# A change to a kernel

A Trainium2 kernel in raw Bass. Each change is traced through the code before it is run; then its result is given, and at the end why.

## The inputs

From the reference program:

~~~python
D_MODEL = 1024
BATCH = 1
SEQ = 256
DEPTH = 2
GRID_W = 64
CTX_LEN = 256
HEAD_DIM = 64
ROPE_THETA = 10000.0
NORM_EPS = 1e-6
NEG_INF = -1e30
SWA_HEADS = 8
SWA_KV_HEADS = 2
WINDOW = 128
BLOCK = 128
RWKV_HEADS = 8
RWKV_WIDTH = RWKV_HEADS * HEAD_DIM
DECAY_LORA = 64
AAA_LORA = 64
GATE_LORA = 128
RWKV_GN_EPS = 64e-5
DIFF_HEADS = 4
DIFF_V_DIM = 2 * HEAD_DIM
DIFF_SUBLN_EPS = 1e-5
N_BRANCHES = 3
D_FF = 2816
N_EXPERTS = 8
TOP_K = 2
D_FF_EXPERT = 3584
MOE_BLOCK = 128
N_DENSE = (DEPTH + 1) // 2
N_MOE = DEPTH // 2
SWA_Q = SWA_HEADS * HEAD_DIM
SWA_KV = SWA_KV_HEADS * HEAD_DIM
RWKV_SPLITS = (RWKV_WIDTH, RWKV_WIDTH, RWKV_WIDTH, DECAY_LORA, DECAY_LORA, AAA_LORA, AAA_LORA, GATE_LORA)
RWKV_COLS = 3 * RWKV_WIDTH + 2 * DECAY_LORA + 2 * AAA_LORA + GATE_LORA
DIFF_QK = DIFF_HEADS * 2 * HEAD_DIM
DIFF_V = DIFF_HEADS * DIFF_V_DIM
IN_SPLITS = (SWA_Q, SWA_KV, SWA_KV, RWKV_COLS, DIFF_QK, DIFF_QK, DIFF_V, N_BRANCHES * D_MODEL)
~~~

The reference program's inputs, by name, type and shape:

~~~text
x: float32 [1, 256, 1024]
c: float32 [1, 1024]
ctx: float32 [1, 256, 1024]
c_ctx: float32 [1024]
ada_w: float32 [2, 1024, 6144]
ada_b: float32 [2, 6144]
pre_mix_g: float32 [2, 1024]
post_mix_g: float32 [2, 1024]
pre_ffn_g: float32 [2, 1024]
post_ffn_g: float32 [2, 1024]
w_in: float32 [2, 1024, 7296]
swa_sink: float32 [2, 8]
rwkv_mu_prev: float32 [2, 1920]
rwkv_mu_next: float32 [2, 1920]
rwkv_w0: float32 [2, 2, 512]
rwkv_w_up: float32 [2, 2, 64, 512]
rwkv_a0: float32 [2, 2, 512]
rwkv_a_up: float32 [2, 2, 64, 512]
rwkv_g_up: float32 [2, 128, 512]
rwkv_k_k: float32 [2, 512]
rwkv_k_a: float32 [2, 512]
rwkv_r_k: float32 [2, 8, 64]
rwkv_lnx_g: float32 [2, 512]
rwkv_lnx_b: float32 [2, 512]
diff_lambda: float32 [2, 4, 64]
diff_subln_g: float32 [2, 128]
proj_swa: float32 [2, 512, 1024]
proj_rwkv: float32 [2, 512, 1024]
proj_diff: float32 [2, 512, 1024]
w_out: float32 [2, 1024, 1024]
ffn_w_gate: float32 [1, 1024, 2816]
ffn_w_up: float32 [1, 1024, 2816]
ffn_w_down: float32 [1, 2816, 1024]
router_w: float32 [1, 1024, 8]
moe_w_gate: float32 [1, 8, 1024, 3584]
moe_w_up: float32 [1, 8, 1024, 3584]
moe_w_down: float32 [1, 8, 3584, 1024]
~~~

## The kernel

This version passes the check below. Parts that the changes do not touch are left out, as marked.

~~~python
import math
from contextlib import ExitStack
import numpy as np
import concourse.bass as bass
from concourse import mybir
D = 1024
T = 512
SEQ = 256
KT = D // 128
HD = 64
CH = 64
NCH = T // CH
FF = 2816
FT = FF // 128
EF = 3584
# ... lines 16 to 21 left out
RT_TILES = RW_COLS // 128
KAPPA = math.exp(-0.5)
BWD = [3, 2, 1, 0, 7, 6, 5, 4]
# ... lines 25 to 50 left out
    eye = np.eye(128, dtype=f)
    blk = np.kron(np.eye(2), np.full((64, 64), 1 / 64)).astype(f)
# ... lines 53 to 64 left out
    stacked = np.concatenate([masks[0] * low, incl, np.ones((128, 2, 64), f)], 2).reshape(128, -1)
# ... lines 66 to 83 left out
        self.banks, self.full, self.free = banks, full, free
# ... lines 85 to 87 left out
    def start(self, name):
        self.starts[name] = self.made
    def begin(self, name):
        self.taken = self.starts[name]
    def claim(self):
        self.due = max(0, self.made - len(self.banks) + 1)
        return self.banks[self.made % len(self.banks)]
    def done(self, name=None):
        self.made += 1
        self.jobs[name] = self.made
    def take(self):
        self.taken += 1
        return self.banks[(self.taken - 1) % len(self.banks)]
# ... lines 101 to 106 left out
        for n, parts in enumerate(chunks):
# ... lines 108 to 111 left out
    def landed(self):
        return self.sems[self.arrived % len(self.sems)], self.in_count[self.arrived]
    def arrive(self):
        self.arrived += 1
        return self.slots[(self.arrived - 1) % len(self.slots)]
    def release(self, ring):
        self.released.append((ring.full, ring.made))
class Halved:
    def __init__(self, sem, name, K, reuse, copies, raw, weight_sum, half, token_sum, tokens_ready=None):
        self.K, self.reuse, self.copies = K, reuse, copies
        self.raw, self.weight_sum, self.half, self.token_sum = raw, weight_sum, half, token_sum
        self.done, self.copied = sem(name + "_half_products"), sem(name + "_halves_copied")
# ... lines 124 to 132 left out
    def __call__(self, sem, k=1):
        self.n[sem.name] = self.n.get(sem.name, 0) + k
        return self.n[sem.name]
def trunk(nc, io, out):
# ... lines 137 to 142 left out
    with ctx:
        def sb(name, shape, dt=f32):
            return ctx.enter_context(nc.sbuf_tensor(name, shape, dt))
        def sem(name):
            return ctx.enter_context(nc.semaphore(name))
        HT = sb("HT", [128, KT, T])
        AT = sb("AT", [128, KT, T])
        SLOTS, SLOT = 3, 4096
        WR = sb("WR", [128, SLOTS, SLOT])
        YA = sb("YA", [128, 4, T])
        YB = sb("YB", [128, 4, T])
        YC = sb("YC", [128, 4, T])
# ... lines 155 to 160 left out
        muc = sb("muc", [128, RT_TILES])
        cvec = sb("cvec", [128, 32])
        sink8, cv2, cv1, cv3 = cvec[:, 8:16], cvec[:, 16:20], cvec[:, 24:28], cvec[:, 28:32]
        RS = sb("RS", [128, 2, T])
# ... lines 165 to 173 left out
        ar = sb("ar", [128, AR_W])
        def V(l, name, i=None):
            a, w = VEC[name]
            a += l * VEC_L
            return vec[:, a:a + w] if i is None else vec[:, a + i:a + i + 1]
# ... lines 179 to 181 left out
        eye, swap, blk, ones = tb("eye"), tb("swap"), tb("blk"), tb("ones")
        masks = tb("masks").rearrange("p (m d c) -> p m d c", m=8, d=2)
        stacked = tb("stacked").rearrange("p (d c) -> p d c", d=2)
        def area(at, n, w=T):
            return ar[:, at:at + n * w].rearrange("p (n w) -> p n w", n=n)
        Rr, Rk, Rv, Rkk = area(0, 4), area(2048, 4), area(4096, 4), area(6144, 4)
        Ra = ar[:, 8192:12288].rearrange("p (d j t) -> p d j t", d=2, j=4)
        CW = CH + 1
        Rc = ar[:, 12288:12288 + 2 * 4 * NCH * CW].rearrange("p (d j c w) -> p d j c w", d=2, j=4, c=NCH)
        TR0 = 12288 + 2 * 4 * NCH * CW
        HTf = HT[:, :, :].rearrange("p k t -> p (k t)")
        tail = [ar[:, TR0 + i * 512:TR0 + i * 512 + 512] for i in range(8)]
        Sst, bonus_tmp = tail[0], tail[7]
        key_rate = tail[1].rearrange("p (d q w) -> p d q w", d=2, q=4)
        BK = [ar[:, TR0 + 1024:TR0 + 2048].rearrange("p (q w) -> p q w", q=8),
              RS[:, :, :].rearrange("p i t -> p (i t)").rearrange("p (q w) -> p q w", q=8)]
        E1, E2, E3 = tail[6], tail[4], tail[5]
        MV = HTf[:, 0:3072].rearrange("p (b n w) -> p b n w", b=2, n=3)
        LT = HTf[:, 3072:3584]
        CC = ar[:, TR0 + 8 * 512:TR0 + 8 * 512 + 8 * CW].rearrange("p (q w) -> p q w", q=8)
        assert TR0 + 8 * 512 + 8 * CW <= AR_W
        tmpO = [HTf[:, 0:512], HTf[:, 512:1024]]
        thw, wdin, adin, gdin, sgd = tail[0:5]
        thw1, adin1 = HTf[:, 1536:2048], HTf[:, 2048:2560]
# ... lines 206 to 211 stand in the diff
        Kd = area(5120, 4)
        Vt = area(7168, 4, 640)
# ... lines 214 to 238 left out
        CAP, NB = 96, 3
        WIDE = (512, 384)
# ... lines 241 to 275 left out
        A = Ring(banks[0:3], sem("a_full"), sem("a_free"))
        V_ = Ring(banks[3:6], sem("v_full"), sem("v_free"))
        S = Ring(banks[6:8], sem("s_full"), sem("s_free"))
# ... lines 279 to 354 left out
        to_pe_a = sem("act_to_pe")
        to_pe_v = sem("vector_to_pe")
        to_act = sem("vector_to_act")
        lam_in, lam_out = sem("exponent_ready"), sem("exponential_ready")
# ... lines 359 to 365 stand in the diff
        centred, decayed = sem("chunk_centred"), sem("chunk_decayed")
        operands_ready, responses_ready = sem("chunk_operands_ready"), sem("chunk_responses_ready")
        pairs_ready, state_ready = sem("turned_pairs_ready"), sem("state_ready")
        turned_ready = sem("inverse_turned")
        bonus_ready = sem("bonus_ready")
# ... lines 371 to 383 left out
        for l in range(2):
# ... lines 385 to 422 left out
            else:
                for e in range(NE):
                    for s_ in range(2):
                        cols = slice(0, 4 * WIDE[0]) if s_ == 0 else slice(4 * WIDE[0], EF)
# ... lines 427 to 429 left out
                    for s_ in range(2):
                        n = WIDE[s_]
                        rows = io["moe_w_down"][0, e, 4 * WIDE[0] * s_:4 * WIDE[0] * s_ + 4 * n, :]
# ... lines 433 to 439 left out
        W = Stream(chunks, w_in, [WR[:, i, :] for i in range(SLOTS)])
        last = [WR[:, (len(chunks) - i) % SLOTS, :] for i in (3, 2, 1)]
# ... lines 442 to 445 left out
        landed, arrive, release = W.landed, W.arrive, W.release
        def lent_tiles(l):
            x, x2 = [WR[:, i, :] for i in lent[l]]
# ... lines 449 to 455 left out
        C0s = (0, SEQ)
# ... lines 457 to 468 left out
        def by_direction(x, i, width, first=0, count=CH):
# ... lines 470 to 475 stand in the diff
            return engine.tensor_tensor(CC.rearrange("p (d j) w -> p d j w", d=2), by_direction(rows, i, CW, 0, CW),
                                        middle.to_broadcast([128, 2, 4, CW]), ALU.subtract)
        marks = {}
# ... lines 479 to 482 left out
        def _(pe):
            seen = Seen()
            pe.wait_ge(vectors_in, 16)
            def mm(o, lhsT, rhs, first, last):
                return pe.matmul(o, lhsT, rhs, start=first, stop=last)
            def ada_product(l, j, ring=S):
                first = l == 0 and j < 4
                if first:
                    pe.wait_ge(*E.landed())
                    w = E.arrive().rearrange("p (k n) -> p k n", k=KT)
                else:
                    pe.wait_ge(*landed())
                    w = arrive().rearrange("p (k n) -> p k n", k=KT)
                bank = ring.claim()
                pe.wait_ge(ring.free, ring.due)
                for k in range(KT):
                    cols = w[:, k, :].rearrange("p (i g c) -> p g i c", g=4, c=32)
# ... lines 500 to 518 left out
            def squares_summed(name, c0, src, order):
# ... lines 520 to 522 left out
                pe.wait_ge(V_.free, V_.due)
# ... lines 524 to 529 left out
            def pair_summed(name, c0, k0, squares, products, squared, logits=False):
                bank = V_.claim()
                if k0 == 0:
                    pe.wait_ge(sw_ready, seen(sw_ready))
                    pe.wait_ge(V_.free, V_.due)
# ... lines 535 to 580 left out
            def spread(name, c0, i=0):
                pe.wait_ge(diag_ready, seen(diag_ready))
                bank = S.claim()
                pe.wait_ge(S.free, S.due)
# ... lines 585 to 630 left out
            def feature_major(w, n_tiles, c0, ring, tag, src=None, first=False, beside=None):
                for i in range(n_tiles):
                    bank = ring.claim()
                    pe.wait_ge(ring.free, ring.due)
                    for k in range(KT):
                        if first and i == 0:
                            pe.wait_ge(at_ready, seen(at_ready))
                        last = mm(bank[:, c0:T], w[:, k, 128 * i:128 * i + 128], (AT if src is None else src)[:, k, c0:T], k == 0,
                                  k == KT - 1)
                    last.then_inc(ring.full, 1)
                    ring.done((tag, i))
# ... lines 642 to 658 stand in the diff
                three = []
                for i in range(3):
                    three.append(V_.claim())
                    pe.wait_ge(V_.free, V_.due)
                    V_.done(("low", l, i))
# ... lines 664 to 690 stand in the diff
                    through(up[:, 0, cols], (thw, thw1)[d], ("decay", d), j)
# ... lines 692 to 704 stand in the diff
                    last = pe.matmul(pair(bank, q, 1 - h if crossed else h), lhs(q, h), rhs(q, h),
# ... lines 706 to 709 left out
            def recurrence(l):
                PB, UV, X, XT, T1, G = lent_tiles(l)
                def against(i, n):
                    b = i % 2
                    bank = []
                    for h in range(2):
                        bank.append(V_.claim())
                        pe.wait_ge(V_.free, V_.due)
                        V_.done(("against", l, i, n + h))
# ... lines 719 to 726 stand in the diff
                    c = CH * (i if q < 4 else BWD[i])
                    last = mm(pair(right_bank, q, 1 - h), Rv[64 * h:64 * h + 64, q % 4, c:c + CH],
                              eye[64 * h:64 * h + 64, 64 * h:64 * h + 64], True, True)
# ... lines 730 to 742 left out
                def level(i, n, beside=None):
# ... lines 744 to 747 left out
                    if beside == "X":
                        pe.wait_ge(operands_ready, seen(operands_ready))
# ... lines 750 to 753 left out
                    for q in range(8):
                        for h in range(2):
                            ins = mm(pair(level_banks[q // 4], q, 1 - h), pair(LT, q, 1 - h), pair(X[n > 0], q, 1 - h), True, True)
                        if q % 4 == 3:
                            ins.then_inc(S.full, 1)
# ... lines 759 to 782 left out
                def inverse_turned(i):
# ... lines 784 to 786 left out
                    for q, h in hq:
# ... lines 788 to 795 stand in the diff
                    V_.done(("y", l, i))
# ... lines 797 to 803 stand in the diff
                        pe.wait_ge(state_ready, seen(state_ready))
                        for q in range(8):
                            for h in range(2):
                                pe.matmul(pair(right_bank, q, 1 - h), pair(MV[:, i % 2, 0, :], q, h), pair(Sst, q, h),
# ... lines 808 to 813 left out
                def from_values(i):
                    pe.wait_ge(V_.free, V_.jobs[("against", l, i, 7)])
                    last = narrow(right_bank, lambda q, h: PB[:, q, h, 0:64], lambda q, h: UV[:, q, h, :], opened=i > 0,
                                  crossed=True)
                    last.then_inc(A.full, 1)
# ... lines 819 to 825 stand in the diff
                               opened=i > 0).then_inc(V_.full, 1)
                def state(i):
                    bank = V_.claim()
                    pe.wait_ge(V_.free, V_.due)
                    narrow(bank, lambda q, h: PB[:, q, h, 128:192], lambda q, h: UV[:, q, h, :]).then_inc(V_.full, 1)
                    V_.done(("state", l, i))
                def bonus(i):
# ... lines 833 to 839 stand in the diff
                    pe.wait_ge(S.free, S.made)
# ... lines 841 to 845 left out
                pe.wait_ge(*landed())
                w = arrive().rearrange("p (k n) -> p k n", k=KT)
                for j in range(4):
                    bank = V_.claim()
                    pe.wait_ge(V_.free, V_.due)
                    for k in range(KT):
# ... lines 852 to 857 left out
                        last = mm(bank, w[:, k, 128 * j:128 * j + 128], AT[:, k, :], k == 0, k == KT - 1)
                    last.then_inc(V_.full, 1)
                    V_.done(("v", l, j))
                    if j:
# ... lines 862 to 868 stand in the diff
                    if i:
# ... lines 870 to 877 left out
                            bonus(i - 1)
# ... lines 879 to 885 stand in the diff
                    inverse_doubled(i, 3)
                    against(i, 4)
                    level(i, 4, "LT" if i < NCH - 1 else None)
# ... lines 889 to 900 left out
            def group_statistic(l, what, j):
                c0 = C0s[l]
                pe.wait_ge(to_pe_v, seen(to_pe_v))
                ring = V_ if what == "mean" else A
                bank = ring.claim()
                pe.wait_ge(ring.free, ring.due)
# ... lines 907 to 916 left out
            def attention_inputs(l):
                c0 = C0s[l]
                w8 = lambda w, n: w[:, 0:KT * n].rearrange("p (k n) -> p k n", k=KT)
                pe.wait_ge(*landed())
# ... lines 921 to 925 left out
                pe.wait_ge(*landed())
# ... lines 927 to 929 left out
                pe.wait_ge(V_.free, V_.due)
# ... lines 931 to 942 left out
                for n in range(2):
                    pe.wait_ge(*landed())
# ... lines 945 to 1455 left out
        def _(act):
# ... lines 1457 to 1460 left out
            def a(ins, s, wait=False):
                own[s.name] = own.get(s.name, 0) + 1
                ins.then_inc(s, 1)
                if wait:
                    act.wait_ge(s, own[s.name])
            def f(out, in_, func, **k):
                return act.activation(out, in_, func, **k)
            def free(ins, name=None):
                ins.then_inc(A.free, 1)
                if name is not None:
                    marks[name] = A.taken
# ... lines 1472 to 1480 left out
            def shifts(c0, m, tiles=range(KT)):
                for k in tiles:
                    for s in range(c0 // SEQ, 2):
                        act.wait_ge(at_scaled, seen(at_scaled))
                        ins = f(AT[:, k, SEQ * s:SEQ * s + SEQ], AT[:, k, SEQ * s:SEQ * s + SEQ], ACT.Identity,
# ... lines 1486 to 1496 left out
            def halves_copied(h, p, part, between=None):
# ... lines 1498 to 1500 left out
                for n, bank, at in ((1, x, 0), (3, x, 1), (4, z, 2)):
                    act.wait_ge(h.done, 7 * p + n)
                    f(part[:, H * at:H * at + H], bank, ACT.Copy).then_inc(h.copied, 1)
                    if between:
                        between(n)
            def halves_out(h, MO, SQ, part):
                for p in range(4):
# ... lines 1508 to 1514 left out
                    f(MO[:, 2 * p + 1, 0:H], x, ACT.Copy).then_inc(h.copied, 1)
                    f(SQ(2 * p + 1)[:, 0:H], x, ACT.Square).then_inc(h.ready, 1)
            def recurrence_inputs(l):
# ... lines 1518 to 1520 left out
                act.wait_ge(V_.free, V_.jobs[("low", l, 0)])
# ... lines 1522 to 1528 stand in the diff
                    act.wait_ge(A.full, A.taken)
                    if n >= 2:
                        act.wait_ge(scanned, 8 * l + n - 1)
                    free(f(sgt[n % 2], bank[:, :], ACT.Sigmoid, bias=V(l, "w0", n)), ("sg", l, n))
# ... lines 1533 to 1551 stand in the diff
                    act.wait_ge(operands_ready, 8 * l + i)
                x = Ra[:, :, 0, :]
                p, d, t = x.ap[0], x.ap[1], x.ap[2]
                for j in range(4):
                    x = Ra[:, 0, j, CH * i:CH * i + CH]
                    both = bass.AP(x.tensor, x.offset, [list(p), [d[0] + CH * (BWD[i] - i), 2], [1, CH]])
                    f(key_rate[:, :, j, :], both, ACT.Identity, scale=V(l, "k_a", j), bias=cv1[:, j:j + 1])
            def decays(l, i, d):
                if d == 0:
                    act.wait_ge(centred, seen(centred))
                qs = slice(4 * d, 4 * d + 4)
# ... lines 1563 to 1569 stand in the diff
                f(eS[:, i % 4, 0, qs], Rc[:, d, :, c, 32], ACT.Exp, scale=-KAPPA)
                a(f(eS[:, i % 4, 1, qs], CC[:, qs, CH if d == 0 else 0], ACT.Exp, scale=-KAPPA), decayed)
            def recurrence(l):
                PB, UV, X, XT, T1, G = lent_tiles(l)
# ... lines 1574 to 1611 left out
            def attention_inputs(l):
                c0 = C0s[l]
                for n, (dst, c) in enumerate([(Qs[:, j, :], c0) for j in range(4)] + [(Ks[:, 0, :], 0)] +
                                             [(Qd[:, j, :], c0) for j in range(4)] +
                                             [(Kd[:, j, :], 0) for j in range(4)]):
                    if n >= (5, 9)[l]:
# ... lines 1618 to 1620 left out
                        else:
                            act.wait_ge(qk.done, 7 * p + 7)
                            f(dst[:, 0:H], qk.banks[p][0][:, 0:H], ACT.Copy).then_inc(qk.copied, 1)
# ... lines 1624 to 1804 left out
        def _(dve):
# ... lines 1806 to 1808 left out
            def v(ins, s=None, wait=True):
                s = s or chain[0]
                own[s.name] = own.get(s.name, 0) + 1
                ins.then_inc(s, 1)
                if wait:
                    dve.wait_ge(s, own[s.name])
            def vf(ins, wait=True):
                ins.then_inc(V_.free, 1)
                if wait:
                    dve.wait_ge(V_.free, V_.taken)
# ... lines 1819 to 1830 left out
            def ada_turned(l, j, ring=S):
                bank = ring.take()
                dve.wait_ge(ring.full, ring.taken)
                TT(mods[:, 4 * j:4 * j + 4, :], columns_turned(l, j, bank),
                   V(l, "ada_b")[:, 4 * j:4 * j + 4].unsqueeze(2).to_broadcast([128, 4, 2]), ALU.add).then_inc(ring.free, 1)
# ... lines 1836 to 2020 left out
            def select(e):
                for b in range(2):
                    r = rt[:, b, :]
                    ins = TS(Psel[:, e % 2, b, :], tb("iota")[:, 0:CAP], r[:, 56 + e:57 + e], r[:, 16 + e:17 + e],
                             ALU.is_equal, ALU.mult)
                    v(ins, chain[0] if b == 0 else to_pe_v, wait=False)
# ... lines 2027 to 2058 left out
            def halves_joined(h, p, which, old, MO, part):
# ... lines 2060 to 2062 left out
                v(TT(HM[which][:, f2, b], old[:, f2, b], MO[:, f2, b], ALU.mult), wait=False)
                if p + h.reuse < 4:
# ... lines 2065 to 2078 stand in the diff
                if n == 13:
# ... lines 2080 to 2085 stand in the diff
                v(TT(muc[:, :], V(l, "mu_p"), V(l, "mu_n"), ALU.add))
                v(TS(muc[:, :], muc[:, :], -1.0, 1.0, ALU.mult, ALU.add))
                v(dve.memset(thw[64:128, :], 0.0), wait=False)
                v(dve.memset(YA[:, :, :], 0.0), wait=False)
                if l:
                    dve.wait_ge(spilled, 16)
# ... lines 2092 to 2097 stand in the diff
                    d, j = n // 4, n % 4
                    dve.wait_ge(A.free, marks[("sg", l, n)])
                    sg = sgt[n % 2]
                    for c in range(NCH):
                        lo, hi = CH * c, CH * c + CH
                        if d == 0:
                            o, i_ = Rc[:, d, j, c, 1:CW], sg[:, lo:hi]
                        else:
# ... lines 2106 to 2140 stand in the diff
            def both(x, i):
                c0, c1 = i, BWD[i]
                end = c1 + (1 if c1 > c0 else -1)
                return x.rearrange("p j (c w) -> p c j w", c=NCH)[:, c0:(end if end >= 0 else None):c1 - c0, :, :]
            def per_q(x):
                return x.rearrange("p (q w) -> p q w", q=8)
            def per_d(x):
                return x.rearrange("p (d j) w -> p d j w", d=2)
            def rates_in(l, i):
                dve.wait_ge(decayed, seen(decayed, 2))
                b = i % 2
                v(TT(per_d(BK[b][:, :, 0:64]), both(Rkk, i), by_direction(Ra, i, CH), ALU.mult), wait=False)
# ... lines 2153 to 2156 left out
            def updates(l, i):
                b = i % 2
                for d in range(2):
                    qs = slice(4 * d, 4 * d + 4)
                    v(STT(per_q(MV[:, b, 0, :])[:, qs, :], Rkk[:, :, tokens(i, d)], -1.0, per_q(E2)[:, qs, :], ALU.mult,
                          ALU.mult), wait=False)
            def operands_scaled(l, i):
                b = i % 2
                scaled = BK[b].rearrange("p q (n w) -> p q n w", n=2)
# ... lines 2166 to 2173 stand in the diff
                def dq(x):
                    return x.rearrange("p (d q w) -> p d q w", d=2, q=4)
                def mk(m):
                    return masks[:, m, :, :].unsqueeze(2).to_broadcast([128, 2, 4, CH])
# ... lines 2178 to 2181 left out
                def masked(i, n):
                    for d in range(2):
                        bank = level_banks[d]
                        TT(dq(T1[i % 2])[:, d], step_product(bank)[:, d],
                           masks[:, M_LEVEL + 1 + n, d, :].unsqueeze(1).to_broadcast([128, 4, CH]), ALU.mult).then_inc(S.free, 1)
# ... lines 2187 to 2193 left out
                def kept(i, n0, n1):
                    for n in range(n0, n1):
# ... lines 2196 to 2203 stand in the diff
                    for d in range(2):
                        c = tokens(i, d)
                        ins = TT(YA[:, :, c], bank[:, 256 * d:256 * d + 256].rearrange("p (q w) -> p q w", q=4),
                                 YA[:, :, c], ALU.add)
                    ins.then_inc(V_.free, 1)
                def state(i):
                    e = eS[:, i % 4, 1, :]
                    v(TT(e, e, eS[:, (i + 1) % 4, 0, :], ALU.mult))
                    scale = e.unsqueeze(2).to_broadcast([128, 8, CH])
                    bank = V_.take()
                    dve.wait_ge(V_.full, V_.taken)
                    if i == 0:
                        v(TT(per_q(Sst), per_q(bank[:, :]), scale, ALU.mult), state_ready)
                        dve.sem_inc(V_.free, 1)
                    else:
# ... lines 2219 to 2225 stand in the diff
                        v(dve.tensor_copy(per_q(MV[rows, b, 2, :]), eye[rows, rows].unsqueeze(1).to_broadcast([64, 8, CH])),
                          wait=b == 0)
# ... lines 2228 to 2237 left out
                v(centre_of(dve, 1), centred, wait=False)
# ... lines 2239 to 2248 left out
                for i in range(NCH):
                    if i:
# ... lines 2251 to 2256 left out
                        masked(i, 1)
                        if i < NCH - 1:
# ... lines 2259 to 2268 stand in the diff
                    else:
                        state(i - 1)
# ... lines 2271 to 2284 left out
            def recurrence_output(l):
# ... lines 2286 to 2293 left out
                v(TT(t[:, 2], AT[:, 4:8, H:T], AT[:, 0:4, H:T], ALU.subtract), input_sums_ready, wait=False)
                v(TT(t[:, 3], AT[:, 4:8, 0:H], t[:, 1], ALU.subtract), input_sums_ready, wait=False)
# ... lines 2296 to 2303 left out
                for j in range(4):
                    y = YA[:, j, c0:T]
                    dve.wait_ge(A.free, marks[("gnroot", l, j)])
# ... lines 2307 to 2311 left out
            def attention_inputs(l):
                bank = V_.take()
                dve.wait_ge(V_.full, V_.taken)
                vf(dve.tensor_copy(Vt[:, :, 0:128], bank[:, :].rearrange("p (b n) -> p b n", b=4)), wait=False)
# ... lines 2316 to 2600 left out
            def experts(p, A, V_, S):
# ... lines 2602 to 2633 left out
                def multiplied(e, s_):
                    gate, up = (A, V_) if e % 2 == 0 else (V_, A)
                    for t in range(NB):
# ... lines 2637 to 2639 left out
                        TT(x, x, bank[:, 0:WIDE[s_]], ALU.mult).then_inc(up.free, 1)
                def hidden_turned(e, s_):
                    up = (V_, A)[e % 2]
                    for t in range(NB):
                        dve.wait_ge(up.free, up.jobs[("up", p, e, s_, t)])
# ... lines 2645 to 2676 left out
        def _(pool):
            ptt = pool.tensor_tensor
            own = {}
            def step(ins, s=pool_step):
                own[s.name] = own.get(s.name, 0) + 1
# ... lines 2682 to 2694 stand in the diff
                for i in range(NCH):
# ... lines 2696 to 2706 stand in the diff
            pool.dma_start(RES[:, :, :], xt).then_inc(reloaded, 16)
            pool.wait_ge(h_ready, 2 * KT)
            pool.dma_start(spill.rearrange("(k p) t -> p k t", p=128), HT[:, :, SEQ:T]).then_inc(spilled, 16)
# ... lines 2710 to 2712 left out
            pool.dma_start(RES[:, :, SEQ:T], spill.rearrange("(k p) t -> p k t", p=128)).then_inc(reloaded, 16)
        @block.sync
        def _(sp):
# ... lines 2716 to 2758 left out
            for i in range(4):
                k = slice(2 * i, 2 * i + 2)
                sp.wait_ge(h_ready, 3 * KT + 2 * i + 2)
                sp.dma_start(out.rearrange("(k p) t -> p k t", p=128)[:, k, :], HT[:, k, SEQ:T]).then_inc(stored, 16)
# ... lines 2763 to 2768 left out
    cols = lambda x: np.asarray(x, f).reshape(-1, 128).T
# ... lines 2770 to 2787 left out
def kernel(**inputs):
# ... lines 2789 to 2792 left out
    io = {n: nc.dram_tensor("in_" + n, a.shape, mybir.dt.float32, kind="ExternalInput").ap() for n, a in arrays.items()}
# ... lines 2794 to 2797 left out
~~~

## The check

Each version is built for the chip and then run in the instruction-level simulator with its race detector on. The run must end, and the outputs must be finite and agree with the reference within bounds. A version can fail by a data race, a semaphore race, a deadlock, NaN or inf, wrong values, a read of memory that it has not written, or a refusal by the build. The simulator fills memory that was never written with NaN and refuses most reads of bytes that still belong to an earlier tile.

## Change 1, to the kernel above

~~~diff
--- before.py
+++ after.py
@@ -206,6 +206,7 @@
         kktmp = [HTf[:, 2560:3072], HTf[:, 3072:3584], tail[5], tail[6]]
         sgt = [HTf[:, 0:512], HTf[:, 512:1024]]
         onesw = HTf[:, 1024:1024 + CH]
+        heads = HTf[:, 3712:3840]
         first_cols, early_cols, input_cols = ar[:, 16384:16512], ar[:, 4096:4224], HTf[:, 3584:3712]
         Qs, Qd = area(0, 4), area(2048, 4)
         Ks = area(4096, 2)
@@ -359,7 +360,6 @@
         to_pool = sem("vector_to_pool")
         roped = sem("tile_rotated")
         scanned = sem("decays_scanned")
-        kk_read = sem("key_root_read")
         p_ready = sem("p_ready")
         m_ready = sem("m_ready")
         es_ready = sem("es_ready")
@@ -470,6 +470,10 @@
             p, d, j = x.ap[0], x.ap[1], x.ap[2]
             at = x.offset + width * i + first
             return bass.AP(x.tensor, at, [list(p), [d[0] + width * (BWD[i] - i), 2], [j[0], 4], [1, count]])
+        def emits(l, i):
+            return l == 0 or i >= 4
+        def parts(l, i):
+            return slice(0, 3, 1 if emits(l, i) else 2)
         def centre_of(engine, i):
             rows = Rc.rearrange("p d j c w -> p d j (c w)")
             middle = by_direction(rows, i, CW, 32, 1)
@@ -642,17 +646,19 @@
                     if beside:
                         beside(i)
             def recurrence_inputs(l):
-                def tile(w, i, name):
-                    bank = V_.claim()
-                    pe.wait_ge(V_.free, V_.due)
+                def tile(w, i, name, ring=V_):
+                    bank = ring.claim()
+                    pe.wait_ge(ring.free, ring.due)
+                    t = slice(C0s[l] if name == "r" else 0, T)
                     for k in range(KT):
-                        last = mm(bank, w[:, k, 128 * i:128 * i + 128], AT[:, k, :], k == 0, k == KT - 1)
-                    last.then_inc(V_.full, 1)
-                    V_.done((name, l, i))
+                        last = mm(bank[:, t], w[:, k, 128 * i:128 * i + 128], AT[:, k, t], k == 0, k == KT - 1)
+                    last.then_inc(ring.full, 1)
+                    ring.done((name, l, i))
                 def through(lhs, rhs, name, j):
                     bank = A.claim()
                     pe.wait_ge(A.free, A.due)
-                    mm(bank, lhs, rhs, True, True).then_inc(A.full, 1)
+                    t = slice(C0s[l] if name == "gate_up" else 0, T)
+                    mm(bank[:, t], lhs, rhs[:, t], True, True).then_inc(A.full, 1)
                     A.done((name, l, j))
                 pe.wait_ge(*landed())
                 w = arrive()[:, 0:KT * 384].rearrange("p (k n) -> p k n", k=KT)
@@ -664,27 +670,33 @@
                 for k in range(KT):
                     pe.wait_ge(at_ready, seen(at_ready))
                     for i in range(3):
-                        last = mm(three[i], w[:, k, 128 * i:128 * i + 128], AT[:, k, :], k == 0, k == KT - 1)
+                        t = slice(C0s[l] if i == 2 else 0, T)
+                        last = mm(three[i][:, t], w[:, k, 128 * i:128 * i + 128], AT[:, k, t], k == 0, k == KT - 1)
                         if k == KT - 1:
                             last.then_inc(V_.full, 1)
                     if l == 0:
                         beside_low(k)
                 release(V_)
+                def key_norms():
+                    bank = A.claim()
+                    pe.wait_ge(A.free, A.due)
+                    pe.wait_ge(to_pe_v, seen(to_pe_v, 4))
+                    for j in range(4):
+                        last = mm(bank[32 * j:32 * j + 32, :], blk[:, 48:80], kktmp[j], True, True)
+                    last.then_inc(A.full, 1)
+                    A.done(("kknorm", l))
+                def key_units(j):
+                    bank = V_.claim()
+                    pe.wait_ge(V_.free, V_.due)
+                    rows = slice(32 * j, 32 * j + 32)
+                    mm(bank, heads[rows, :], RS[rows, 1, :], True, True).then_inc(V_.full, 1)
+                    V_.done(("unit", l, j))
                 pe.wait_ge(tables_in, 48 if l else 32)
+                S.start(("inputs", l))
                 if l == 0:
-                    S.start(("inputs", l))
                     ada_product(l, 4)
-                for n in range(8):
+                def rates_through(n):
                     d, j = n // 4, n % 4
-                    if j == 0:
-                        pe.wait_ge(*landed())
-                        w = arrive().rearrange("p (k n) -> p k n", k=KT)
-                    tile(w, j, ("k", "r")[d])
-                    if n == 0:
-                        pe.wait_ge(*landed())
-                        up = arrive()[:, 0:3 * 512].rearrange("p (i n) -> p i n", i=3)
-                    if n == 3:
-                        release(V_)
                     cols = slice(128 * j, 128 * j + 128)
                     if n == 0:
                         pe.wait_ge(to_pe_a, seen(to_pe_a))
@@ -692,13 +704,33 @@
                     if n == 0:
                         pe.wait_ge(V_.free, V_.jobs[("low", l, 2)])
                     through(up[:, 1, cols], (adin, adin1)[d], ("rate", d), j)
-                    if n >= 4:
+                for n in range(8):
+                    d, j = n // 4, n % 4
+                    if j == 0:
+                        pe.wait_ge(*landed())
+                        w = arrive().rearrange("p (k n) -> p k n", k=KT)
+                    if n == 6:
+                        rates_through(7)
                         pe.wait_ge(to_pe_v, seen(to_pe_v))
-                        through(blk, kktmp[j], "kknorm", j)
+                        key_units(0)
+                    if n == 7:
+                        for u in range(1, 4):
+                            key_units(u)
+                    tile(w, j, ("k", "r")[d], S if n == 0 else V_)
+                    if n == 0:
+                        pe.wait_ge(*landed())
+                        up = arrive()[:, 0:3 * 512].rearrange("p (i n) -> p i n", i=3)
+                        rates_through(0)
+                    if n == 3:
+                        release(V_)
+                    if n < 6:
+                        rates_through(n + 1)
                     if n == 4:
+                        key_norms()
                         pe.wait_ge(to_pe_a, seen(to_pe_a))
-                    if n >= 4:
-                        through(up[:, 2, cols], sgd, "gate_up", j)
+                    if n in (4, 5):
+                        for u in (2 * n - 8, 2 * n - 7):
+                            through(up[:, 2, 128 * u:128 * u + 128], sgd, "gate_up", u)
                 release(A)
             def narrow(bank, lhs, rhs, opened=False, more=False, crossed=False):
                 for q, h in hq:
@@ -719,8 +751,8 @@
                     for q in (n, n + 1):
                         for h in range(2):
                             rows = slice(64 * h, 64 * h + 64)
-                            last = mm(bank[h][:, 192 * (q - n):192 * (q - n) + 192].rearrange("p (n w) -> p n w", n=3),
-                                      BK[b][rows, q, :], MV[rows, b, :, 64 * q:64 * q + 64], True, True)
+                            last = mm(bank[h][:, 192 * (q - n):192 * (q - n) + 192].rearrange("p (n w) -> p n w", n=3)[:, parts(l, i), :],
+                                      BK[b][rows, q, :], MV[rows, b, parts(l, i), 64 * q:64 * q + 64], True, True)
                             if q == n + 1:
                                 last.then_inc(V_.full, 1)
                 def value_turned(i, q, h):
@@ -788,8 +820,6 @@
                         last = mm(pair(gram_bank, q, 1 - h), pair(t1, q, 1 - h), pair(x, q, 1 - h), True, True)
                     last.then_inc(A.full, 1)
                     A.done(("XT", l, i))
-                def emits(i):
-                    return not (l == 1 and i < 4)
                 def y_bank(i):
                     bank = V_.claim()
                     pe.wait_ge(V_.free, V_.due)
@@ -797,7 +827,7 @@
                     return bank
                 def from_state(i):
                     bank = None
-                    if i and emits(i):
+                    if i and emits(l, i):
                         bank = y_bank(i)
                     pe.wait_ge(A.free, A.jobs[("vt", l, i, 1)])
                     if i:
@@ -819,7 +849,7 @@
                     A.done(("G", l, i))
                 def y_of_chunk(i, bank):
                     pe.wait_ge(A.free, A.jobs[("U", l, i, 1)])
-                    if emits(i):
+                    if emits(l, i):
                         if bank is None:
                             bank = y_bank(i)
                         narrow(bank, lambda q, h: UV[:, q, h, :], lambda q, h: PB[:, q, h, 64:128],
@@ -833,7 +863,8 @@
                     bank = V_.claim()
                     pe.wait_ge(V_.free, V_.due)
                     pe.wait_ge(bonus_ready, seen(bonus_ready))
-                    mm(bank, blk, bonus_tmp, True, True).then_inc(V_.full, 1)
+                    t = slice(C0s[l], T)
+                    mm(bank[:, t], blk, bonus_tmp[:, t], True, True).then_inc(V_.full, 1)
                     V_.done(("bonus", l, i))
                 def gram_alone(i):
                     pe.wait_ge(operands_ready, seen(operands_ready))
@@ -862,7 +893,8 @@
                         level(0, j - 1)
                 pe.wait_ge(V_.free, V_.jobs[("v", l, 3)])
                 inverse_doubled(0, 2, values=True)
-                pe.wait_ge(responses_ready, seen(responses_ready))
+                if emits(l, 0):
+                    pe.wait_ge(responses_ready, seen(responses_ready))
                 against(0, 0)
                 ybank = None
                 for i in range(NCH):
@@ -879,7 +911,8 @@
                         level(i, 2)
                         state(i - 1)
                         inverse_doubled(i, 2, values=True)
-                        pe.wait_ge(responses_ready, seen(responses_ready))
+                        if emits(l, i):
+                            pe.wait_ge(responses_ready, seen(responses_ready))
                         against(i, 0)
                     level(i, 3, "X" if i < NCH - 1 else None)
                     against(i, 2)
@@ -1522,7 +1555,8 @@
                 f(thw[0:64, :], wdin[0:64, :], ACT.Tanh)
                 a(f(thw1[64:128, :], wdin[64:128, :], ACT.Tanh), to_pe_a)
                 act.wait_ge(V_.free, V_.jobs[("low", l, 2)])
-                a(f(sgd, gdin, ACT.Sigmoid), to_pe_a)
+                t = slice(C0s[l], T)
+                a(f(sgd[:, t], gdin[:, t], ACT.Sigmoid), to_pe_a)
                 for n in range(8):
                     d, j = n // 4, n % 4
                     bank = A.take()
@@ -1533,19 +1567,19 @@
                     bank = A.take()
                     act.wait_ge(A.full, A.taken)
                     free(f(Ra[:, d, j, :], bank[:, :], ACT.Sigmoid, bias=V(l, "a0", n)), ("rate", l, n))
-                    if n >= 4:
+                    if n == 5:
                         bank = A.take()
                         act.wait_ge(A.full, A.taken)
-                        if j:
-                            act.wait_ge(kk_read, 4 * l + j)
-                        free(f(RS[:, 0, :], bank[:, :], ACT.Sqrt, scale=64.0), ("kkroot", l, j))
-                    if n >= 4:
-                        bank = A.take()
-                        act.wait_ge(A.full, A.taken)
-                        free(f(YB[:, j, :], bank[:, :], ACT.Copy), ("g", l, j))
+                        free(f(RS[:, 0, :], bank[:, :], ACT.Sqrt, scale=64.0), ("kkroot", l))
+                    if n in (5, 6):
+                        for u in (2 * n - 10, 2 * n - 9):
+                            bank = A.take()
+                            act.wait_ge(A.full, A.taken)
+                            free(f(YB[:, u, t], bank[:, t], ACT.Copy), ("g", l, u))
                 for d in range(2):
                     decays(l, 0, d)
                     if d == 0:
+                        act.wait_ge(A.free, marks[("rate", l, 7)])
                         rates(l, 0)
             def rates(l, i):
                 if i:
@@ -1563,7 +1597,8 @@
                 inc = slice(1, CW) if d == 0 else slice(0, CH)
                 exc = slice(0, CH) if d == 0 else slice(1, CW)
                 v = lambda x: x.rearrange("p (q w) -> p q w", q=8)[:, qs, :]
-                f(v(E1), CC[:, qs, inc], ACT.Exp, scale=-KAPPA)
+                if emits(l, i):
+                    f(v(E1), CC[:, qs, inc], ACT.Exp, scale=-KAPPA)
                 f(v(E2), CC[:, qs, exc], ACT.Exp, scale=-KAPPA)
                 f(v(E3), CC[:, qs, inc], ACT.Exp, scale=KAPPA)
                 c = i if d == 0 else BWD[i]
@@ -2065,14 +2100,15 @@
                     output_weights(h, p + h.reuse)
                 dve.wait_ge(h.copied, 4 * p + 4)
                 v(TT(HM[which][:, f2, a], old[:, f2, a], MO[:, f2, a], ALU.mult), hm_ready, wait=False)
-            def shifted(l, n):
-                bank = V_.take()
-                dve.wait_ge(V_.full, V_.taken)
+            def shifted(l, n, ring=V_):
+                bank = ring.take()
+                dve.wait_ge(ring.full, ring.taken)
                 x = ([Rr[:, j, :] for j in range(4)] + [Rk[:, j, :] for j in range(4)] + [Rv[:, j, :] for j in range(4)] +
                      [wdin, adin, gdin])[n]
-                v(TS(x, bank[:, :], muc[:, n:n + 1], None, ALU.mult))
-                x2 = x.rearrange("p (s t) -> p s t", s=2)
-                b2 = bank[:, :].rearrange("p (s t) -> p s t", s=2)
+                t = slice(C0s[l] if n < 4 or n == 14 else 0, T)
+                v(TS(x[:, t], bank[:, t], muc[:, n:n + 1], None, ALU.mult))
+                x2 = x[:, t].rearrange("p (s t) -> p s t", t=SEQ)
+                b2 = bank[:, t].rearrange("p (s t) -> p s t", t=SEQ)
                 v(STT(x2[:, :, 1:SEQ], b2[:, :, 0:SEQ - 1], V(l, "mu_p", n), x2[:, :, 1:SEQ], ALU.mult, ALU.add))
                 ins = STT(x2[:, :, 0:SEQ - 1], b2[:, :, 1:SEQ], V(l, "mu_n", n), x2[:, :, 0:SEQ - 1], ALU.mult,
                           ALU.add)
@@ -2080,6 +2116,9 @@
                     v(ins)
                     v(dve.tensor_copy(adin1[64:128, :], adin[64:128, :]))
                     vf(dve.memset(adin[64:128, :], 0.0))
+                elif ring is S:
+                    ins.then_inc(S.free, 1)
+                    dve.wait_ge(S.free, S.taken)
                 else:
                     vf(ins)
             def recurrence_inputs(l):
@@ -2092,6 +2131,10 @@
                 v(dve.memset(thw1[0:64, :], 0.0), wait=False)
                 v(dve.memset(adin1[0:64, :], 0.0), wait=False)
                 v(dve.memset(onesw, 1.0), wait=False)
+                for j in range(4):
+                    rows = slice(32 * j, 32 * j + 32)
+                    v(dve.tensor_copy(heads[rows, :].rearrange("p (h w) -> p h w", h=2),
+                                      eye[rows, 32 * j:32 * j + 32:16].unsqueeze(2).to_broadcast([32, 2, 64])))
                 for d in range(2):
                     v(dve.memset(Rc[:, d, :, :, 0 if d == 0 else CH], 0.0))
                 def scans(n):
@@ -2106,35 +2149,48 @@
                             o, i_ = Rc[:, d, j, c, CH - 1::-1], (sg[:, hi - 1:lo - 1:-1] if lo else sg[:, hi - 1::-1])
                         ins = dve.tensor_tensor_scan(o, onesw, i_, 0.0, ALU.mult, ALU.add)
                         v(ins, dve_step if c < NCH - 1 else scanned, wait=False)
+                def key_roots():
+                    dve.wait_ge(A.free, marks[("kkroot", l)])
+                    v(TS(RS[:, 1, :], RS[:, 0, :], 1e-12, None, ALU.max))
+                    v(dve.reciprocal(RS[:, 1, :], RS[:, 1, :]), to_pe_v)
                 def key_unit(j):
-                    dve.wait_ge(A.free, marks[("kkroot", l, j)])
-                    v(TS(RS[:, 1, :], RS[:, 0, :], 1e-12, None, ALU.max), kk_read)
-                    v(dve.reciprocal(RS[:, 1, :], RS[:, 1, :]))
-                    v(TT(Rkk[:, j, :], Rkk[:, j, :], RS[:, 1, :], ALU.mult))
+                    bank = V_.take()
+                    dve.wait_ge(V_.full, V_.taken)
+                    vf(TT(Rkk[:, j, :], Rkk[:, j, :], bank[:, :], ALU.mult))
                 for n in (12, 13, 14):
                     shifted(l, n)
+                S.begin(("inputs", l))
                 if l == 0:
-                    S.begin(("inputs", l))
+                    ada_turned(l, 4)
                 for n in range(8):
-                    shifted(l, 4 + n if n < 4 else n - 4)
-                    if n == 0 and l == 0:
-                        ada_turned(l, 4)
+                    if n == 6:
+                        scans(7)
+                        dve.wait_ge(scanned, 8 * l + 8)
+                        v(centre_of(dve, 0), centred, wait=False)
+                        key_unit(0)
+                    if n == 7:
+                        for j in range(1, 4):
+                            key_unit(j)
+                    shifted(l, 4 + n if n < 4 else n - 4, S if n == 0 else V_)
                     if n < 4:
                         v(TS(Rkk[:, n, :], Rk[:, n, :], V(l, "k_k", n), None, ALU.mult))
                         v(TT(kktmp[n], Rkk[:, n, :], Rkk[:, n, :], ALU.mult), to_pe_v)
-                    scans(n)
-                    if n >= 4:
-                        key_unit(n - 4)
-                dve.wait_ge(scanned, 8 * l + 8)
+                    if n == 0:
+                        v(TS(cv2, V(l, "k_a"), -2.0, 2.0, ALU.mult, ALU.add))
+                        v(TT(cv2, cv2, V(l, "r_k"), ALU.mult), wait=False)
+                        v(TT(cv3, V(l, "k_a"), V(l, "r_k"), ALU.mult), wait=False)
+                        v(TS(cv1, V(l, "k_a"), -1.0, 1.0, ALU.mult, ALU.add))
+                        scans(0)
+                    if n < 6:
+                        scans(n + 1)
+                    if n == 4:
+                        key_roots()
                 dve.wait_ge(A.free, marks[("rate", l, 7)])
-                v(TS(cv2, V(l, "k_a"), -2.0, 2.0, ALU.mult, ALU.add))
-                v(TT(cv2, cv2, V(l, "r_k"), ALU.mult), wait=False)
-                v(TT(cv3, V(l, "k_a"), V(l, "r_k"), ALU.mult), wait=False)
-                v(TS(cv1, V(l, "k_a"), -1.0, 1.0, ALU.mult, ALU.add))
-            def bonus_out(j):
+            def bonus_out(l, j):
                 bank = V_.take()
                 dve.wait_ge(V_.full, V_.taken)
-                STT(YC[:, j, :], bank[:, :], 64.0, Rv[:, j, :], ALU.mult, ALU.mult).then_inc(V_.free, 1)
+                t = slice(C0s[l], T)
+                STT(YC[:, j, t], bank[:, t], 64.0, Rv[:, j, t], ALU.mult, ALU.mult).then_inc(V_.free, 1)
             def tokens(i, d):
                 c = i if d == 0 else BWD[i]
                 return slice(CH * c, CH * c + CH)
@@ -2166,8 +2222,9 @@
                 v(TT(scaled, scaled, per_q(E3).unsqueeze(2).to_broadcast([128, 8, 2, 64]), ALU.mult), operands_ready,
                   wait=False)
             def responses(l, i):
-                v(TT(per_d(per_q(MV[:, i % 2, 1, :])), both(Rr, i), per_d(per_q(E1)), ALU.mult), responses_ready,
-                  wait=False)
+                if emits(l, i):
+                    v(TT(per_d(per_q(MV[:, i % 2, 1, :])), both(Rr, i), per_d(per_q(E1)), ALU.mult), responses_ready,
+                      wait=False)
             def recurrence(l):
                 PB, UV, X, XT, T1, G = lent_tiles(l)
                 eyes = MV[:, 0, 2, :]
@@ -2196,8 +2253,14 @@
                         bank = V_.take()
                         dve.wait_ge(V_.full, V_.taken)
                         q, h = n // 2 * 2, n % 2
-                        TT(PB[:, q:q + 2, h, :], bank[:, 0:384].rearrange("p (q w) -> p q w", q=2),
-                           stacked[:, q // 4, :].unsqueeze(1).to_broadcast([128, 2, 192]), ALU.mult).then_inc(V_.free, 1)
+                        if emits(l, i):
+                            TT(PB[:, q:q + 2, h, :], bank[:, 0:384].rearrange("p (q w) -> p q w", q=2),
+                               stacked[:, q // 4, :].unsqueeze(1).to_broadcast([128, 2, 192]), ALU.mult).then_inc(V_.free, 1)
+                        else:
+                            x = PB[:, q:q + 2, h, :].rearrange("p q (n w) -> p q n w", n=3)[:, :, 0:3:2, :]
+                            y = bank[:, 0:384].rearrange("p (q n w) -> p q n w", q=2, n=3)[:, :, 0:3:2, :]
+                            m = stacked[:, q // 4, :].rearrange("p (n w) -> p n w", n=3)[:, 0:3:2, :]
+                            TT(x, y, m.unsqueeze(1).to_broadcast([128, 2, 2, 64]), ALU.mult).then_inc(V_.free, 1)
                 def emitted(i):
                     bank = V_.take()
                     dve.wait_ge(V_.full, V_.taken)
@@ -2219,7 +2282,6 @@
                         TT(Sst, bank[:, :], Sst, ALU.add).then_inc(V_.free, 1)
                         dve.wait_ge(V_.free, V_.taken)
                         v(TT(per_q(Sst), per_q(Sst), scale, ALU.mult), state_ready, wait=False)
-                v(centre_of(dve, 0), centred, wait=False)
                 for b in range(2):
                     for h in range(2):
                         rows = slice(64 * h, 64 * h + 64)
@@ -2259,10 +2321,10 @@
                             operands_scaled(l, i + 1)
                             responses(l, i + 1)
                         turned(i, 1)
-                        if not (l == 1 and i - 1 < 4):
+                        if emits(l, i - 1):
                             emitted(i - 1)
                         if i <= 4:
-                            bonus_out(i - 1)
+                            bonus_out(l, i - 1)
                     masked(i, 2)
                     if i == 0:
                         v(dve.memset(UV[0:64, :, :, :], 0.0), uv_cleared, wait=False)
@@ -2682,13 +2744,14 @@
                 ins.then_inc(s, 1)
                 pool.wait_ge(s, own[s.name])
             def bonus(l, j):
-                t = bonus_tmp
+                c = slice(C0s[l], T)
+                t = bonus_tmp[:, c]
                 if j:
                     pool.wait_ge(V_.free, V_.jobs[("bonus", l, j - 1)])
-                step(ptt(t, Ra[:, 0, j, :], Ra[:, 1, j, :], ALU.add))
+                step(ptt(t, Ra[:, 0, j, c], Ra[:, 1, j, c], ALU.add))
                 step(pool.tensor_scalar(t, t, cv3[:, j:j + 1], cv2[:, j:j + 1], ALU.mult, ALU.add))
-                step(ptt(t, t, Rk[:, j, :], ALU.mult))
-                step(ptt(t, t, Rr[:, j, :], ALU.mult), bonus_ready)
+                step(ptt(t, t, Rk[:, j, c], ALU.mult))
+                step(ptt(t, t, Rr[:, j, c], ALU.mult), bonus_ready)
             def recurrence(l):
                 XT = lent_tiles(l)[3]
                 four = lambda x: x.rearrange("p (d q w) -> p d q w", d=2, q=4)
@@ -2696,11 +2759,14 @@
                     pool.wait_ge(S.free, S.jobs[("gram", l, i, "LT")])
                     step(ptt(four(XT[0]), four(LT), masks[:, M_PAIR_T, :, :].unsqueeze(2).to_broadcast([128, 2, 4, CH]),
                              ALU.mult), pairs_ready)
+                    if i + 2 < NCH:
+                        if emits(l, i + 1):
+                            pool.wait_ge(responses_ready, (8 - 3 if l else 1) + i + 1)
+                        else:
+                            pool.wait_ge(operands_ready, 8 * l + i + 2)
+                        centre_of(pool, i + 2).then_inc(centred, 1)
                     if i < 4:
                         bonus(l, i)
-                    if i + 2 < NCH:
-                        pool.wait_ge(responses_ready, 8 * l + i + 2)
-                        centre_of(pool, i + 2).then_inc(centred, 1)
             xt = io["xt"].rearrange("(k p) t -> p k t", p=128)
             recurrence(0)
             pool.wait_ge(to_pool, 1)
~~~

### Trace

1. Hunks, in order.
- 206: `heads = HTf[:, 3712:3840]`.
- 359: `kk_read` removed.
- 470: `emits`, `parts` added.
- 642: `tile` gains a ring, and `tile` and `through` gain column slices.
- 664: `key_norms` (A bank, four 32-partition outputs), `key_units` (V_ banks), `S.start` for both layers.
- 692: `rates_through(n)` runs one step ahead; tile 0 uses S.
- 719, 788, 797, 819: `against` writes parts 0 and 2 where nothing is emitted.
- 833, 862, 879: half-width bonus; `responses_ready` waits conditional.
- 1522, 1533, 1563: ACT order, half gate, E1 skipped.
- 2065, 2080: `shifted` takes a ring and half columns.
- 2092, 2106: `heads` built from `eye`; `key_roots`, `key_unit`, centring of chunk 0, cv constants moved.
- 2166, 2196, 2219, 2259: responses, masks and outputs conditional.
- 2682, 2696: Pool bonus halves; centring put before bonus, with new waits.

2. Do the A jobs match? PE: decay/rate for n=0..5, then kknorm, g0, g1, decay/rate 6, g2, g3, decay/rate 7. ACT takes decay/rate through n=5, kknorm at `if n == 5`, then u=0,1; at n=6 decay/rate 6 and u=2,3; at n=7 the last pair. The orders are identical, 21 jobs against 24, both 0 modulo 3.

3. V_ and S. PE on V_: low 0..2, tiles 1..5, unit 0, tile 6, units 1..3, tile 7. DVE: shifted 12..14, shifted for n=1..5, `key_unit(0)`, n=6, units 1..3, n=7. Both are 14 jobs, up from 11, with the same remainder 2. On S, layer 0 has ada 4 and tile 0, and layer 1 tile 0 alone; DVE begins at the same start and takes the same jobs. The S count changes parity against the fixed `gram_bank` and `banks[6]`. Could a level overwrite an unread bank? `gram_alone` carries `pe.wait_ge(S.free, S.made)`, which covers all earlier S jobs in `gram_bank` and `banks[6]`, and the `pe.wait_ge(A.free, A.made)` right after it covers the A jobs in the level banks.

4. Is there a cycle in the inputs? Scans run one ahead: DVE at n needs sigmoid n+1, produced by `rates_through(n + 1)` after tile n. ACT at n=5 waits for scanned 8l+4, which is scan 3, already issued. kknorm follows, and its DVE need is the last `kktmp`, made at DVE n=3. `key_roots` at DVE n=4 waits for that root, and PE reaches `key_norms` in its own n=4. At n=6, ACT's decay 7 waits for scanned 8l+6, scan 5, done. PE then issues unit 0 before tile 6. No cycle appears. `to_pe_v`: four kktmp increments against `seen(to_pe_v, 4)`, one reciprocal against one wait. `to_pe_a`: two and two.

5. Do the key norms compute the right thing? `blk[:, 48:80]` has columns 48..63 of head 0 and 64..79 of head 1. Rows 32j..32j+15 of the bank hold head 0's mean, and the next 16 head 1's. Sqrt with scale 64 restores the sum. `heads` has ones in row 32j for columns 0..63 and row 32j+16 for 64..127, so K=32 products spread the two reciprocals correctly. All 128 RS rows are written. The Trainium skill (TensorE page) admits row and column tiles at 0/32/64/96. The four norm outputs are column tiles in disjoint quadrants of one bank. The unit products, from different row tiles, use separate V_ banks, with a free wait before bank reuse, so the PSUM page's row-tile collision does not arise.

6. Who fills `heads`? DVE, from `eye`, with waited copies at the start of the inputs. The bytes 3712:3840 lie past `input_cols` and past MV and LT (3584). For layer 1 the `spilled` wait precedes. Has `eye` landed? PE waits for `tables_in` 32 only later in its stream; DVE's own earlier table waits are in left-out lines. This is the earliest printed DVE read of `eye` in the phase. Nothing printed decides it, so it stays an open risk rather than a finding.

7. Moved constants and scratch. cv1..cv3 are written at n=0; ACT reads cv1 after waiting for `centred`, a later DVE increment. cv2 and cv3 reach Pool through the later gram chain. `decays(l, 0, d)` writes tail[4] (sgd), tail[5] and tail[6] (kktmp 2, 3): ACT has already met A.full for all gate products and kknorm. `rates(l, 0)` needs rate 7; the new `marks[("rate", l, 7)]` wait supplies it. DVE still waits for rate 7 before the recurrence overwrites thw1 and adin1 with MV. RS is reused as BK[1] only at chunk 1, after every `key_unit` met V_.full.

8. Weights. `release(V_)` at n=3 follows tile 3; the S tile 0 was issued earlier on the in-order PE. `release(A)` now has rate 7 as its last A job, before tiles 6 and 7. Does this release the r weights early? Arrivals are k, up, r, and the releases are V_ for k, then A. If the stream pairs them in order, A belongs to `up`, whose last use is rate 7. The pairing lines are left out, so this rests on that order.

9. Half widths in layer 1. Rr, gdin, sgd, YB, bonus_tmp and YC are produced for 256:512. Emitted chunks are i=4..7, with BWD 7,6,5,4, all in that half. `recurrence_output` starts at c0. `shifted` with t=SEQ gives one sequence there and both in layer 0; `n == 14` matches low tile i=2.

10. Skipped part 1. `parts` is 0,2 for layer 1, i<4. Matmul output and rhs are both [.., 2, 64]; the mask reads only 0 and 2 and writes PB parts 0 and 2. PB 64:128 is read only under `emits`. Each TT has shape [128,2,2,64], three free dimensions, as `by_direction` already has. Later starts in the bank clear only bits, and nothing accumulates there.

11. Does dropping the responses wait lose the order for MV part 0 and BK? In the loop, `operands_scaled` stands directly before `responses`, so `updates`, if covered earlier, precedes it; PE waits for `operands_ready` before `level(i, 3, "X")` of the prior chunk. Chunk 0's preamble is partly left out, but `gram_alone` waits for operands too.

12. Pool counts. Layer 0: responses for i+1 give i+2; the wait is 1+i+1. Layer 1, i=3: first response of the layer is 9; the wait is 5+3+1=9. i=5: third response is 11; the wait is 11. For i=0..2: `operands_ready` 8+i+2 is exactly chunk i+1. CC's readers have finished because `rates_in` waited for `decayed`. E1 is neither written nor read before chunk 4.

13. Centring before bonus: can Pool block PE? Pool pass i waits for the responses or operands of chunk i+1, made no later than DVE pass i, while PE in pass i needs `bonus_ready` of i-1, made in Pool pass i-1, which needed only those of chunk i. The dependency goes back one pass, so no cycle. `bonus(i)` waits for bonus i-1 freed by `bonus_out(l, i - 1)` in DVE pass i. For `centred`, DVE posts 0 and 1, Pool the rest, each after the former was consumed.

14. Weighing. Ring orders, counts, banks and shapes all close. The riskiest new access is DVE's early read of `eye` for `heads`, which no printed wait covers and no printed line convicts; the next is the `release(A)` threshold. Among the accesses that can be closed, the Pool centring is the riskiest, closed by `pool.wait_ge(responses_ready, (8 - 3 if l else 1) + i + 1)`. The forecast is a pass, with a data race as the remaining risk.

Verdict before the run: it passes the check (chance of passing: 69 in 100).

### Result

The version passed the check. It also gave the right result on a Trainium2 chip.

## Why change 1 passed

A near version failed with a data race:

~~~text
RaceCondition: Single-core race (core 0)
READ(ar) without proper synchronization with prior op WRITE(ar) which is Activation instruction #50, but this READ is only synchronized with Activation instructions through #49.
Prior Instruction I-27824 : ACT Activation wait:S[a_full]>=25 out=[dt.float32@ar_set+11776:[[21064, 128], [1, 512]]] in=[dt.float32@bank0_set:[[512, 128], [1, 512]], dt.float32@vec_set+125:[[310, 128], [1, 1]], 1, 0] func=ActivationFunctionType.Sigmoid  update:S[a_free]++1
[cut]
~~~

From that version to this one:

~~~diff
--- before.py
+++ after.py
@@ -1580,4 +1580,5 @@
                     decays(l, 0, d)
                     if d == 0:
+                        act.wait_ge(A.free, marks[("rate", l, 7)])
                         rates(l, 0)
             def rates(l, i):
~~~

The weak point is ACT's own read of `Ra` in `rates(l, 0)`. Before the change, DVE met `dve.wait_ge(A.free, marks[("rate", l, 7)])` before `centre_of(dve, 0)`. ACT's `centred` wait in `decays(l, 0, 0)` therefore also covered the last rate sigmoid. The change moves the centring to `n == 6`, behind only `scanned` 8l+8. Scan 7 waits for `("sg", l, 7)`, the sigmoid just before rate 7 on ACT. `centred` now says nothing about rate 7, so ACT needs `act.wait_ge(A.free, marks[("rate", l, 7)])`.

The near version lacks only that line. Its message names a Sigmoid writing `ar_set+11776`, which is 8192 + 7·512, or `Ra[:, 1, 3, :]`: rate 7. Being synchronized through #49 but not #50 fits `sg` 7 and then rate 7. The reader is not named; likely it is the `Identity` over `both` in `rates`.

The deciding rule fits the message: on ACT, issue order alone does not order a read after a write. The Trainium skill's VectorE page agrees, with a stale ScalarE accumulator output read by the next operation. The near version on a chip: not run.

The trace in hindsight. The forecast was right. Step 7 decided it: it found that `rates(l, 0)` needs rate 7 and closed this with the new `marks[("rate", l, 7)]` wait. It did not say that the moved centring had taken the old cover away, and step 14 ranked the Pool centring and `eye` above it.

The recount gives 21 A jobs against 24, 14 V_ jobs against 11, and Pool waits of 9 at i=3 and 11 at i=5.

Step 6 (has `eye` landed) and step 8 (which arrival `release(A)` pairs with) rested on left-out lines. The simulator pass settles both for the checker. The chip run gave the right result but proves no ordering.

To carry over. When a signal is moved earlier past a wait, list every consumer that relied on that wait through the signal, the engine that itself wrote the data included, and check that each is still ordered after that write's completion, by its own wait, an explicit drain or another signal that covers it.
